# A change to a kernel

A Trainium2 kernel in raw Bass for eight cores. Each change is traced through the code before it is run; then its result is given, and at the end why.

## The inputs

From the reference program:

~~~python
D_MODEL = 1024
BATCH = 4
SEQ = 4096
DEPTH = 1
CONV_DIM = D_MODEL
CONV_GROUPS = 8
CONV_K = 3
MLSTM_HEADS = 4
MLSTM_DQK = 128
MLSTM_DV = 256
MLSTM_DIM = MLSTM_HEADS * MLSTM_DV
CHUNK = 128
D_FF = 2816
N_MOD = 6
EPS = 1e-6
IN_SIZES = (CONV_DIM, CONV_DIM, CONV_DIM,
            MLSTM_HEADS * MLSTM_DQK, MLSTM_HEADS * MLSTM_DQK,
            MLSTM_DIM, MLSTM_DIM, MLSTM_HEADS, MLSTM_HEADS,
            D_MODEL, D_MODEL)
N_IN = 3 * CONV_DIM + 2 * MLSTM_HEADS * MLSTM_DQK + 2 * MLSTM_DIM + 2 * MLSTM_HEADS + 2 * D_MODEL
F_GATE_OFFSET = 3 * CONV_DIM + 2 * MLSTM_HEADS * MLSTM_DQK + 2 * MLSTM_DIM + MLSTM_HEADS
kernel_name = "hybrid_conv_mlstm_adaln_block"
def setup_inputs(seed: int = 0) -> dict:
    key = jax.random.key(seed)
    ks = jax.random.split(key, 20)
    f32 = jnp.float32
    nrm = lambda k, shape, scale: jax.random.normal(k, shape, f32) * scale
    b_in = nrm(ks[6], (DEPTH, N_IN), 0.01)
    f_bias = jnp.linspace(3.0, 6.0, MLSTM_HEADS, dtype=f32)
    b_in = b_in.at[:, F_GATE_OFFSET:F_GATE_OFFSET + MLSTM_HEADS].add(f_bias)
    return {
        "x": nrm(ks[0], (BATCH, SEQ, D_MODEL), 1.0),
        "c": nrm(ks[1], (BATCH, D_MODEL), 1.0),
        "w_ada": nrm(ks[2], (DEPTH, D_MODEL, N_MOD * D_MODEL), 0.5 * D_MODEL ** -0.5),
        "b_ada": nrm(ks[3], (DEPTH, N_MOD * D_MODEL), 0.01),
        "g_norm_mix": 1.0 + nrm(ks[4], (DEPTH, D_MODEL), 0.05),
        "w_in": nrm(ks[5], (DEPTH, D_MODEL, N_IN), D_MODEL ** -0.5),
        "b_in": b_in,
        "conv_mix_w": nrm(ks[7], (DEPTH, CONV_K, CONV_DIM), CONV_K ** -0.5),
        "mlstm_head_g": 1.0 + nrm(ks[8], (DEPTH, MLSTM_HEADS, MLSTM_DV), 0.05),
        "w_proj_conv": nrm(ks[9], (DEPTH, CONV_DIM, D_MODEL), CONV_DIM ** -0.5),
        "w_proj_mlstm": nrm(ks[10], (DEPTH, MLSTM_DIM, D_MODEL), MLSTM_DIM ** -0.5),
        "w_out": nrm(ks[11], (DEPTH, D_MODEL, D_MODEL), D_MODEL ** -0.5),
        "g_norm_ffn": 1.0 + nrm(ks[12], (DEPTH, D_MODEL), 0.05),
        "w_up": nrm(ks[13], (DEPTH, D_MODEL, 2 * D_FF), D_MODEL ** -0.5),
        "conv_ffn_w": nrm(ks[14], (DEPTH, CONV_K, D_FF), CONV_K ** -0.5),
        "w_down": nrm(ks[15], (DEPTH, D_FF, D_MODEL), D_FF ** -0.5),
        "g_final": 1.0 + nrm(ks[16], (D_MODEL,), 0.05),
    }
~~~

## The kernel

This version passes the check below. Parts that the changes do not touch are left out, as marked.

~~~python
import numpy as np
import concourse.bass as bass
import concourse.mybir as mybir
from concourse.bass_utils import run_bass_kernel_spmd
from contextlib import ExitStack
F32 = mybir.dt.float32
BF16 = mybir.dt.bfloat16
AF = mybir.ActivationFunctionType
ALU = mybir.AluOpType
AX = mybir.AxisListType
D = 1024
DFF = 2816
# ... lines 13 to 15 left out
NFF = 22
HAL = 4
# ... lines 18 to 24 left out
PC_B, PC_ADA, PC_GMIX, PC_GFFN, PC_CW, PC_CWF, PC_GH, PC_BG, PC_FLAG, PC_C = 0, 56, 104, 112, 120, 144, 210, 218, 226, 227
NPC = 235
SH1, SH2 = 0, 24
KS = [(0, 8), (8, 8), (16, 6)]
CHUNKS = [[(C0 - HAL, HAL, 2048 - HAL)] + [(C0 + i * 128, 128, 2048 + i * 128) for i in range(8)],
# ... lines 30 to 36 stand in the diff
XSEQ = [(c * 128, PLAST if c == NPF - 1 else 128) for c in range(NPF)] + [(2048 - HAL, HAL)] + [(2048 + i * 128, 128) for i in range(8)]
XBUF = [n % 10 for n in range(NPF)] + [n % 6 for n in range(9)]
def group_of(kind, st, c):
    return next(g for g, cs in enumerate(GROUPS[kind][st]) if c in cs)
def chunks_in(st, t0, n):
    return [c for c, (a, p, _) in enumerate(CHUNKS[st]) if a < t0 + n and t0 < a + p]
def groups_in(kind, st, t0, n):
    return sorted({group_of(kind, st, c) for c in chunks_in(st, t0, n)})
def blocks_in(st, c):
    t0, p, _ = CHUNKS[st][c]
# ... lines 47 to 51 left out
def mix_orders(st):
    nb, nch = len(TBS[st]), NCH[st]
    fill, at, t = [], {}, 0.0
# ... lines 55 to 107 left out
    order = lambda v: [x for _, x in sorted(v, key=lambda e: e[0])]
    return pe, order(act), order(dve)
MIX = [mix_orders(0), mix_orders(1)]
QSEQ = [("G0", 2), ("q", 0), ("G1", 2), ("q", 1), ("G2", 2), ("q", 2), ("G3", 2), ("q", 3), ("G4", 2), ("G5", 2)]
KSEQ = [[("G0", 0), ("k", 0), ("G1", 0), ("k", 1), ("G2", 0), ("k", 2), ("G3", 0), ("k", 3), ("G4", 0), ("state", 0)],
# ... lines 113 to 128 stand in the diff
def weight_tiles():
    out = {}
    for n in (2, 3, 0, 1):
        out["ada", n] = ("w_ada", n * TW, 8, 512)
    out["k", 0] = ("w_in", IN_K, 8, 512)
    for st in range(2):
# ... lines 135 to 167 left out
WT = weight_tiles()
# ... lines 169 to 177 left out
    def up(self, fam, *key, n=1):
        self.total[fam] = self.total.get(fam, 0) + n
        self.value[(fam,) + key] = self.total[fam]
        return self.sem(fam), n
    def at(self, fam, *key):
        return self.sem(fam), (1 if self.known is None else self.known[(fam,) + key])
# ... lines 184 to 189 left out
class Banks:
    def __init__(self, known):
        self.known, self.at, self.held, self.n, self.kept = known, {}, {}, 0, set()
    def _own(self, b, name, freed):
        before = self.held.get(b)
        self.held[b] = (freed,) + name
        return [before] if before else []
    def take(self, name, freed):
        b = self.n
        while b in self.kept:
            b = (b + 1) % 8
        self.n = (b + 1) % 8
        self.at[name] = b
        return b, self._own(b, name, freed)
# ... lines 204 to 208 left out
        self.at[name] = b
# ... lines 210 to 212 left out
        self.at[name] = b
        return b, self._own(b, name, freed)
    def of(self, name):
        return 0 if self.known is None else self.known[name]
class Slots:
# ... lines 218 to 222 left out
    def before(self, n):
# ... lines 224 to 234 left out
    K = Ctx()
    K.nc = nc
    dram = lambda name, shape, kind="ExternalInput": nc.dram_tensor(name, list(shape), F32, kind=kind).ap()
    K.dr = {n: dram(n, s) for n, s in (
        ("xin", [4096, D]), ("pcol", [128, NPC]), ("bada_row", [1, 2048]), ("b_row", [1, 1536]), ("g_final", [1, D]),
        ("w_gate", [128, 64]), ("w_ada", [128, 12 * TW]), ("w_in", [128, 16 * TW]), ("w_proj_conv", [128, 2 * TW]),
        ("w_proj_mlstm", [128, 2 * TW]), ("w_out", [128, 2 * TW]), ("w_up_a", [128, 8 * DFF]), ("w_up_g", [128, 8 * DFF]),
        ("w_down", [128, 2 * 22 * 512]))}
    K.dr["y"] = dram("y", [2048, D], kind="ExternalOutput")
    with ExitStack() as es:
        K.T = Tally(nc, es, known and known["sem"])
        K.P = Banks(known and known["bank"])
        K.S = Slots(known and known["slot"])
# ... lines 248 to 254 left out
def layout(K, es):
# ... lines 256 to 258 left out
    K.identb = sb("identb", [128, 128], BF16)
    K.identf = sb("identf", [128, 128])
    K.maskf = sb("maskf", [128, 128])
    K.onesf = sb("onesf", [128, 128])
    K.onesb = sb("onesb", [128, 128], BF16)
    K.pcol = sb("pcol_t", [128, NPC])
    K.modc = sb("modc", [128, 48])
    K.G1 = sb("G1", [128, 8])
    K.G2 = sb("G2", [128, 8])
    K.bqs = sb("bqs", [128, 4])
    K.scol = sb("scol", [128, 8], BF16)
    K.scolbc = sb("scolbc", [128, 8, 128], BF16)
    K.wgate = sb("wgate", [128, 8, 8], BF16)
    K.gt1bc = sb("gt1bc", [128, D], BF16)
    K.gt2bc = sb("gt2bc", [128, D], BF16)
    K.gfinbc = sb("gfinbc", [128, D])
    K.bvbc = sb("bvbc", [128, D], BF16)
    K.C32 = sb("C32", [128, 4, 257])
    K.Cb = sb("Cb", [128, 4, 257], BF16)
    K.mcarry = sb("mcarry", [1, 4])
    K.uhalo = sb("uhalo", [128, 8, 2])
    K.ahalo = sb("ahalo", [128, NFF, 2])
    K.wslot = [sb(f"wslot{i}", [128, 8, 512], BF16) for i in range(NSLOT)]
    K.xt = [sb(f"xt{i}", [128, D])[:] for i in range(2)]
    K.xnb = [sb(f"xnb{i}", [128, D], BF16) for i in range(4)]
    K.sqj = sb("sqj", [128, D], BF16)
    K.stat = sb("stat", [128, 3 * 72])
    K.sml = [sb(f"sml{i}", [128, 12]) for i in range(2)]
    K.gmt = {n: sb("gm_" + n, [128, 64]) for n in ("abs", "e", "logf", "alpha", "b", "tmp", "wG", "sold", "dmin", "wGp")}
    K.gmr = {n: sb("gr_" + n, [1, 72]) for n in ("arow", "grow", "mb", "mp", "sold")}
    K.acol = sb("gm_acol", [128, 1])
    K.graw = sb("graw", [128, 16, 8])
    K.graws = sb("graws", [128, 9, 8])
    K.psum = es.enter_context(nc.psum_tensor("psum", [128, 8, 512], F32))
# ... lines 293 to 298 left out
    def at(region, o, shape, dt=F32):
        n = 1
        for s_ in shape[1:]:
            n *= s_
        b0 = off[region] + o
        if dt == BF16:
            v = flat[0:shape[0], b0 // 4:b0 // 4 + n // 2].bitcast(BF16)
        else:
            v = flat[0:shape[0], b0 // 4:b0 // 4 + n]
        if len(shape) == 3:
            v = v.rearrange("p (a b) -> p a b", b=shape[2])
        elif len(shape) == 4:
            v = v.rearrange("p (a b c) -> p a b c", b=shape[2], c=shape[3])
        return v
    K.hT = at("A", 0, [128, 8, NTP], BF16)
    K.sgoT = at("B", 0, [128, 8, NTP], BF16)
    K.qT = at("C", 0, [128, 4, NTP], BF16)
    K.kT = at("C", 8320, [128, 4, NTP], BF16)
    K.zT = at("C", 0, [128, 8, NTP], BF16)
    K.ktok = at("D", 0, [128, 9, 512], BF16)
    K.vaug = at("D", 9216, [128, 9, 4, 257], BF16)
    K.ycT = at("E", 0, [128, 8, NTP], BF16)
    K.x1 = at("D", 0, [128, 8, D])
    K.xt = K.xt + [at("C", i * 4096, [128, D]) for i in range(4)] + [at("A", i * 4096, [128, D]) for i in range(4)]
    K.xs = at("F", 0, [128, NTP])
    K.u = at("F", 4160, [128, NTP + 2])
    K.t3 = at("F", 8336, [128, NTP])
    K.sgf = [at("F", 0, [128, NTP]), at("F", 8336, [128, NTP])]
    K.Sm = [at("F", 12512 + i * 1024, [128, 4, 128], BF16) for i in range(2)]
    K.Xs = at("F", 14560, [128, 4, 257])
    K.sg = [at("F", i * 2080, [128, NTP], BF16) for i in range(2)]
    K.zc = [at("F", 4160 + i * 4160, [128, NTP]) for i in range(2)]
    K.badabc = at("F", 18688, [128, 512])
    K.act = ([at("B", j * 2080, [128, NTP], BF16) for j in range(8)] + [at("C", j * 2080, [128, NTP], BF16) for j in range(8)]
             + [at("F", j * 2080, [128, NTP], BF16) for j in range(6)])
    K.as_ = [at("F", 12480 + i * 4168, [128, NTP + 2]) for i in range(2)]
    K.t3f = [at("E", 16640 - 8320 + i * 4160, [128, NTP]) for i in range(2)]
    K.xnp = [at("D", i * 2048, [128, D], BF16) for i in range(13)] + [at("E", i * 2048, [128, D], BF16) for i in range(3)]
    K.kwp = at("B", 0, [128, 16, 512], BF16)
    K.hTp = [at("F", i * 8192, [128, 8, 512], BF16) for i in range(2)]
    K.MT = at("F", 0, [128, 8, 512], BF16)
    K.nsb = at("F", 16384, [128, 512])
    K.shn = [at("F", 18432 + i * 2048, [128, 512]) for i in range(2)]
    K.bkbc = at("E", 3 * 2048, [128, 512], BF16)
    def wv(key):
        _, _, kc, ncol = WT[key]
        i = K.S.place[key]
        return K.wslot[i][:].rearrange("p k n -> p (k n)")[:, 0:kc * ncol].rearrange("p (k n) -> p k n", n=ncol)
    K.wv = wv
    K.row = lambda n, c, w=1: K.gmr[n][0:1, c * 4:(c + w) * 4]
    names = ([("p", c) for c in range(NPF)] + [("f", st, i) for st in range(2) for i in range(NCH[st])]
             + [("h2", st, c) for st in range(2) for c in range(NCH[st])] + [("y", st, c) for st in range(2) for c in range(8)])
    K.stat_of = {n: i * 3 for i, n in enumerate(names)}
    seq = ([(("f", 0, i), i % 4) for i in range(9)] + [(("hm", 0, c), c % 4) for c in range(9)]
           + [(("h2", 0, c), (9 + c) % 4) for c in range(9)] + [(("f", 1, c), (18 + c) % 4) for c in range(8)]
           + [(("hm", 1, c), c % 4) for c in range(8)] + [(("h2", 1, c), (26 + c) % 4) for c in range(8)])
    K.xnb_of, K.xnb_before, held = {}, {}, {}
    for name, i in seq:
        K.xnb_of[name] = i
# ... lines 358 to 367 stand in the diff
        return ("D", st, c, 1)
    return ("tr", kind, st, group_of(kind, st, c), 7)
def pe_program(K):
    pe, T, P, S, psum = K.nc.tensor, K.T, K.P, K.S, K.psum
    def freed(olds):
        for o in olds:
            ev = T.at(*o)
            if T.new("pe", ev):
                pe.wait_ge(*ev)
    def weights(key, gated=None):
        ev = T.at(f"w{S.place[key]}", *key) if gated is None else T.at("gated", *key)
# ... lines 379 to 383 left out
        b, olds = P.take(("ada", n), "dve_out")
# ... lines 385 to 389 left out
    def ada_bcast(n):
        w = weights(("ada", n))
        b, olds = P.take(("ada", n), "dve_out")
        freed(olds)
        for k in range(8):
            ins = pe.matmul(psum[:, b, :], lhsT=K.scolbc[:, k, :], rhs=w[:, k, :], start=(k == 0), stop=(k == 7))
        ins.then_inc(*T.up("psum", "ada", n))
    def ada(n):
# ... lines 398 to 407 stand in the diff
                ins = pe.matmul(psum[:, b, c:c + p], lhsT=a[0:p, k * 128:(k + 1) * 128], rhs=K.identb[0:p, 0:p], start=True, stop=True)
                c += p
# ... lines 410 to 416 stand in the diff
        t0, n = TBS[st][i]
        b, olds = P.take(name + (i,), freed_by)
        freed(olds)
        for k in range(8):
            need_h(kind, st, t0, n, k)
            ins = pe.matmul(psum[:, b, 0:n], lhsT=w[:, k, col0:col0 + 128], rhs=K.hT[:, k, t0:t0 + n], start=(k == 0), stop=(k == 7))
        ins.then_inc(*T.up("psum", *name, i))
    def unit_h(kind, name, st, key, col0, freed_by, blocks=None):
# ... lines 425 to 434 left out
        b, olds = P.take(("kp", c), "dve_out")
# ... lines 436 to 447 left out
    def stage_gates(st):
        b, olds = P.take(("gs", st), "dve_out")
        freed(olds)
        for c, (t0, p, _) in enumerate(CHUNKS[st]):
# ... lines 452 to 454 left out
        ins.then_inc(*T.up("psum", "gs", st))
# ... lines 456 to 503 left out
        b, olds = P.take(("sn",), "dve_out")
# ... lines 505 to 520 left out
    def values(st, c, half):
        t0, p, _ = CHUNKS[st][c]
        w = weights(("v", st, half))
        b, olds = P.take(("v", st, c, half), "dve_out")
# ... lines 525 to 538 left out
    def mem_K(st, c):
        t0, p, _ = CHUNKS[st][c]
        b, olds = P.take(("K", st, c), "dve_out")
# ... lines 542 to 546 left out
    def mem_A(st, c):
        t0, p, _ = CHUNKS[st][c]
        b, olds = P.take(("S", st, c), "dve_out")
# ... lines 550 to 554 left out
    def mem_X(st, c, pair):
        t0, p, _ = CHUNKS[st][c]
        xb, olds = P.take2(("X", st, c, pair), "act_out")
        freed(olds)
        for ev in (T.at("dve_out", "v", st, c, 1), T.at("dve_out", "S", st, c), T.at("Cb", st, c)):
# ... lines 560 to 568 left out
        ev = T.at("dve_out", "K", st, c)
# ... lines 570 to 576 left out
    def mem_D(st, c, half):
        t0, p, _ = CHUNKS[st][c]
        hm = K.xnb[K.xnb_of["hm", st, c]]
        b, olds = P.take(("D", st, c, half), "dve_out")
# ... lines 581 to 649 left out
    def out_proj(st):
        for kind, c in OUT_PE[st]:
# ... lines 652 to 654 left out
            t0, p, _ = CHUNKS[st][c]
# ... lines 656 to 663 left out
                            pe.wait_ge(*ev)
                    ins = pe.matmul(psum[0:p, b, :], lhsT=K.zT[:, k, t0:t0 + p], rhs=w[:, k, :], start=(k == 0), stop=(k == 7))
                ins.then_inc(*T.up("psum", "out", st, c, i))
        for i in range(2):
# ... lines 668 to 674 stand in the diff
            blocks = (range(1), range(1, nb), range(nb))[part]
            key = ("u" + kind, st, j // 4)
            unit_h("h2", key[:1] + (st, j), st, key, (j % 4) * 128, "act_out" if kind == "a" else "dve_out", blocks)
            if part > 0 and (j % 4 == 3 or j == NFF - 1):
                S.free(key, "psum", *key[:1], st, j, nb - 1)
    def down(st):
        main = [c for c in range(NCH[st]) if CHUNKS[st][c][1] == 128]
# ... lines 682 to 741 left out
def act_program(K):
    act, T, P, psum, pcol, modc = K.nc.scalar, K.T, K.P, K.psum, K.pcol, K.modc
    def col(i):
        return pcol[:, i:i + 1]
    def norm(name, src, written, p):
        s = K.stat_of[name]
# ... lines 748 to 757 stand in the diff
        transp(("p", g), K.hTp[g % 2], 0, sum(XSEQ[c][1] for c in range(g * 4, g * 4 + 4)), K.G1, SH1)
    def group_cols(kind, st, g):
        cs = GROUPS[kind][st][g]
        return CHUNKS[st][cs[0]][0], sum(CHUNKS[st][c][1] for c in cs)
# ... lines 762 to 767 left out
    def evac(name, st, i, out, func, **kw):
        t0, n = TBS[st][i]
        act.activation(out=out[:, t0:t0 + n], in_=psum[:, P.of(name + (i,)), 0:n], func=func, **kw)._wait_ge(*T.at("psum", *name, i)).then_inc(*T.up("act_out", *name, i))
# ... lines 771 to 776 left out
    def gate_step(kind, st):
        ng = NGC[st] * 4
        gm, gr = K.gmt, K.gmr
        if kind == "G0":
            act.activation(out=gm["e"][:, 0:ng], in_=gm["abs"][:, 0:ng], func=AF.Exp, scale=-1.0)._wait_ge(*T.at("gate", "abs", st)).then_inc(*T.up("gate_act", "e", st))
            act.activation(out=gm["e"][:, 0:ng], in_=gm["e"][:, 0:ng], func=AF.Ln, bias=1.0)._wait_ge(*T.at("gate_act", "e", st)).then_inc(*T.up("gate_act", "ln", st))
        elif kind == "G1":
            act.activation(out=gr["grow"][:, 0:ng], in_=psum[0:1, P.of(("g1", st)), 0:ng], func=AF.Copy)._wait_ge(*T.at("psum", "g1", st)).then_inc(*T.up("act_out", "g1", st))
        elif kind == "G3":
            act.activation(out=gr["arow"][:, 0:ng], in_=psum[0:1, P.of(("g3", st)), 0:ng], func=AF.Copy)._wait_ge(*T.at("psum", "g3", st)).then_inc(*T.up("act_out", "g3", st))
        elif kind == "G4" and st < 2:
            act.activation(out=K.row("sold", 0, NGC[st]), in_=K.row("sold", 0, NGC[st]), func=AF.Exp)._wait_ge(*T.at("gate", "sold_in", st)).then_inc(*T.up("gate_act", "sold", st))
        elif kind == "G5":
# ... lines 790 to 792 left out
            act.activation(out=gm["sold"][:, 0:ng], in_=psum[:, P.of(("g5", st)), 0:ng], func=AF.Copy)._wait_ge(*T.at("psum", "g5", st)).then_inc(*T.up("act_out", "g5", st))
            act.activation(out=gm["wG"][:, 0:ng], in_=gm["tmp"][:, 0:ng], func=AF.Exp)._wait_ge(*T.at("gate", "tmp", st)).then_inc(*T.up("wG", st))
            act.activation(out=gm["dmin"][:, 0:ng], in_=gm["b"][:, 0:ng], func=AF.Exp, scale=-1.0)._wait_ge(*T.at("dve_out", "g4", st)).then_inc(*T.up("dmin", st))
    def prefix_state():
        for accs in PASSES:
            for _, fb in accs:
                if fb is None:
                    act.activation(out=K.nsb, in_=psum[:, P.of(("Mn",)), :], func=AF.Copy)._wait_ge(*T.at("psum", "Mn")).then_inc(*T.up("act_out", "Mn"))
                    act.wait_ge(*T.at("act_out", "Mn"))
# ... lines 802 to 804 left out
                act.activation(out=K.shn[fb % 2], in_=K.nsb, func=AF.Identity, scale=modc[:, SH1 + fb:SH1 + fb + 1]).then_inc(*T.up("shn", fb))
    def need(*evs):
        for ev in evs:
            if T.new("act", ev):
                act.wait_ge(*ev)
    def mem_Cb(st, c):
# ... lines 811 to 814 left out
        else:
            need(T.at("act_out", "g5", 1), T.at("psum", "X", 0, NCH[0] - 1, 1))
        for h in range(4):
            if c > 0:
                need(T.at("dve_out", "P", st, c - 1, h))
            ins = act.activation(out=K.Cb[:, h, :], in_=K.C32[:, h, :], func=AF.Identity, scale=K.gmt["sold"][:, c * 4 + h:c * 4 + h + 1])
        ins.then_inc(*T.up("Cb", st, c))
    def mem_X(st, c, pair):
# ... lines 823 to 829 stand in the diff
        p = CHUNKS[st][c][1]
        sm = K.sml[c % 2]
        need(T.at("d4", st, c))
        for h in range(4):
            ins = act.activation(out=K.sqj[0:p, h * 256:(h + 1) * 256], in_=K.Xs[0:p, h, 0:256], func=AF.Square, scale=sm[0:p, h:h + 1],
                                 accum_out=sm[0:p, 4 + h:5 + h])
        ins.then_inc(*T.up("s4a", st, c))
        act.activation(out=sm[0:p, 4:8], in_=sm[0:p, 4:8], func=AF.Sqrt, scale=1.0 / 256, bias=EPS)._wait_ge(*T.at("s4a", st, c)).then_inc(*T.up("s4", st, c))
    def mem_hm(st, c):
        p = CHUNKS[st][c][1]
        sm = K.sml[c % 2]
        hm = K.xnb[K.xnb_of["hm", st, c]]
# ... lines 842 to 844 left out
        ins.then_inc(*T.up("hm", st, c))
    def mix(st):
        nb = len(TBS[st])
        for kind, *a in MIX[st][1]:
# ... lines 849 to 854 left out
            elif kind == "tap2":
# ... lines 856 to 858 left out
                act.activation(out=K.t3[:, T0S[st]:NT], in_=K.u[:, 2 + T0S[st]:NT + 2], func=AF.Identity, scale=col(PC_CW + j * 3 + 2))._wait_ge(
# ... lines 860 to 864 left out
            elif a[0] == "o":
                _, j, i = a
# ... lines 867 to 869 left out
            elif a[0] == "x":
                _, j, i = a
# ... lines 872 to 876 left out
    def merge(st):
        nb = len(TBS[st])
        for j in range(8):
# ... lines 880 to 883 left out
            for i in range(nb):
                act.wait_ge(*T.at("dve_out", "pc", st, j, i))
# ... lines 886 to 896 left out
    def up_a(st, j, blocks):
        cw = PC_CWF + j * 3
        a_s, t3 = K.as_[j % 2], K.t3f[j % 2]
        if j >= 2:
            act.wait_ge(*T.at("taps_f", st, j - 2, len(TBS[st]) - 1))
        for i in blocks:
            evac(("ua", st, j), st, i, a_s[:, 2:], AF.Copy)
        e0, e1 = TBS[st][blocks[0]][0], sum(TBS[st][blocks[-1]])
        if j >= 2:
            act.wait_ge(*T.at("dve_out", "ug", st, j - 2, len(TBS[st]) - 1))
        act.activation(out=t3[:, e0:e1], in_=a_s[:, 2 + e0:2 + e1], func=AF.Identity, scale=col(cw + 2))._wait_ge(*(T.at("a", st, j) if st == 0 and blocks[0] == 0 else T.at("act_out", "ua", st, j, blocks[-1]))).then_inc(*T.up("tapf2", st, j, blocks[-1]))
# ... lines 908 to 914 stand in the diff
                up_a(st, j, (range(1), range(1, nb), range(nb))[part])
    def down(st):
        main = [c for c in range(NCH[st]) if CHUNKS[st][c][1] == 128]
        for i in range(2):
            for n, c in enumerate(main):
# ... lines 920 to 940 left out
    act.wait_ge(*T.at("xn", "p", 9))
# ... lines 942 to 947 left out
    act.wait_ge(*T.at("xn", "f", 0, 8))
# ... lines 949 to 969 left out
def dve_program(K):
    dve, T, P, psum, pcol, modc = K.nc.vector, K.T, K.P, K.psum, K.pcol, K.modc
# ... lines 972 to 978 left out
    def ada_cols(n):
        dve.tensor_tensor(out=modc[:, n * 4:n * 4 + 4], in0=psum[:, P.of(("ada", n)), 0:4], in1=pcol[:, PC_ADA + n * 4:PC_ADA + n * 4 + 4],
                          op=ALU.add)._wait_ge(*T.at("psum", "ada", n)).then_inc(*T.up("dve_out", "ada", n))
    def ada_bcast(n):
        dst, half = (K.gt1bc, n - 4) if n < 6 else (K.gt2bc, n - 10)
        dve.wait_ge(*T.at("bada", n))
        dve.tensor_tensor(out=dst[:, half * 512:(half + 1) * 512], in0=psum[:, P.of(("ada", n)), :], in1=K.badabc, op=ALU.add)._wait_ge(*T.at("psum", "ada", n)).then_inc(
# ... lines 986 to 988 left out
    def gain(n, behind):
        dst, sc0, g0 = ((K.G1, 8, PC_GMIX), (K.G2, 32, PC_GFFN))[n - 1]
        dve.scalar_tensor_tensor(out=dst[:], in0=modc[:, sc0:sc0 + 8], scalar=1.0, in1=pcol[:, g0:g0 + 8], op0=ALU.add, op1=ALU.mult)._wait_ge(*T.at("dve_out", "ada", behind)).then_inc(
# ... lines 992 to 997 left out
    def norm(name, src, dst, p, behind=None):
# ... lines 999 to 1001 left out
        dve.tensor_scalar(out=dst, in0=src, scalar1=rs, scalar2=None, op0=ALU.mult).then_inc(*T.up("xn", *name))
    def norm_xnb(name, src, p):
        before = K.xnb_before[name]
        norm(name, src, K.xnb[K.xnb_of[name]][0:p, :], p, T.at("psum", *read_by_pe(before)) if before else None)
    def norm_x(n):
        p = XSEQ[n][1]
        src = K.xt[XBUF[n]][0:p, :]
        if n < NPF:
            norm(("p", n), src, K.xnp[n][0:p, :], p)
# ... lines 1011 to 1020 stand in the diff
        transp(("p", g), K.hTp[g % 2], 0, sum(XSEQ[c][1] for c in range(g * 4, g * 4 + 4)), K.G1, SH1)
    def group_cols(kind, st, g):
        cs = GROUPS[kind][st][g]
        return CHUNKS[st][cs[0]][0], sum(CHUNKS[st][c][1] for c in cs)
# ... lines 1025 to 1030 left out
    def prefix_keys(c):
        p = XSEQ[c][1]
        dve.tensor_tensor(out=K.kwp[0:p, c, :], in0=psum[0:p, P.of(("kp", c)), :], in1=K.bkbc[0:p, :], op=ALU.add)._wait_ge(*T.at("psum", "kp", c)).then_inc(*T.up("dve_out", "kp", c))
# ... lines 1034 to 1036 left out
    def stage_gates(st):
        b = P.of(("gs", st))
        dve.wait_ge(*T.at("psum", "gs", st))
# ... lines 1040 to 1043 left out
        gate_evac(K.graws, b, c0, NCH[st], 128).then_inc(*T.up("dve_out", "gs", st))
    def gate_step(kind, st):
# ... lines 1046 to 1054 left out
        if kind == "G0":
            dve.scalar_tensor_tensor(out=v("abs"), in0=fg, scalar=-1.0, in1=fg, op0=ALU.mult, op1=ALU.max)._wait_ge(*(T.at("dve_out", "gp") if st == 2 else T.at("dve_out", "gs", st))).then_inc(*T.up("gate", "abs", st))
# ... lines 1057 to 1064 left out
        elif kind == "G2":
            dve.tensor_reduce(out=K.acol[0:ng, :], in_=psum[0:ng, P.of(("g2", st)), 0:128], axis=AX.X, op=ALU.max)._wait_ge(*T.at("psum", "g2", st)).then_inc(*T.up("gate", "g2", st))
        elif kind == "G4" and st == 2:
            dve.wait_ge(*T.at("act_out", "g3", st))
# ... lines 1069 to 1077 left out
        elif kind == "G4":
            dve.wait_ge(*T.at("act_out", "g3", st))
# ... lines 1080 to 1090 left out
            if st == 0:
                dve.tensor_scalar(out=row("sold", 1), in0=row("sold", 1), scalar1=pcol[0:1, PC_FLAG:PC_FLAG + 1], scalar2=None, op0=ALU.mult).then_inc(
# ... lines 1093 to 1130 left out
    def need(*evs):
        for ev in evs:
            if T.new("dve", ev):
                dve.wait_ge(*ev)
# ... lines 1135 to 1172 left out
    def mem_D(st, c, half):
        t0, p, _ = CHUNKS[st][c]
# ... lines 1175 to 1178 left out
    def mix(st):
        nb, t0_ = len(TBS[st]), T0S[st]
        for kind, *a in MIX[st][2]:
# ... lines 1182 to 1185 left out
            elif kind == "sgo":
                j, = a
                dve.tensor_scalar(out=K.sgoT[:, j, t0_:NT], in0=K.sgf[j % 2][:, t0_:NT], scalar1=col(PC_GH + j), scalar2=None, op0=ALU.mult)._wait_ge(
                    *T.at("act_out", "o", st, j, nb - 1)).then_inc(*T.up("sgo", st, j))
# ... lines 1190 to 1195 left out
            elif kind == "u_out":
                j, = a
                if st == 0:
                    dve.tensor_scalar(out=K.u[:, 2 + t0_:2 + t0_ + HAL], in0=K.u[:, 2 + t0_:2 + t0_ + HAL], scalar1=flag, scalar2=None, op0=ALU.mult)._wait_ge(
                        *T.at("dve_out", "c", st, j, 0)).then_inc(*T.up("u_flag", j))
                dve.tensor_copy(out=K.uhalo[:, j, :], in_=K.u[:, NT:NT + 2])._wait_ge(*T.at("dve_out", "c", st, j, nb - 1)).then_inc(*T.up("uh", st, j))
            elif kind == "taps":
# ... lines 1203 to 1205 left out
                dve.scalar_tensor_tensor(out=K.t3[:, t0_:NT], in0=K.u[:, 1 + t0_:NT + 1], scalar=col(cw + 1), in1=K.t3[:, t0_:NT], op0=ALU.mult, op1=ALU.add)._wait_ge(
                    *T.at("tap2", st, j)).then_inc(*T.up("tap1", st, j))
                dve.scalar_tensor_tensor(out=K.t3[:, t0_:NT], in0=K.u[:, t0_:NT], scalar=col(cw), in1=K.t3[:, t0_:NT], op0=ALU.mult, op1=ALU.add)._wait_ge(
# ... lines 1209 to 1224 left out
            elif a[0] == "c":
                _, j, i = a
                t0, n = TBS[st][i]
                need(T.at("act_out", "x", st, j, i))
                dve.scalar_tensor_tensor(out=K.u[:, 2 + t0:2 + t0 + n], in0=psum[:, P.of(("c", st, j, i)), 0:n], scalar=col(PC_B + 16 + j),
                                         in1=K.xs[:, t0:t0 + n], op0=ALU.add, op1=ALU.mult)._wait_ge(*T.at("psum", "c", st, j, i)).then_inc(
                    *T.up("dve_out", "c", st, j, i))
            elif a[0] == "b":
                _, j, i = a
                t0, n = TBS[st][i]
                need(T.at("taps", st, j))
                dve.scalar_tensor_tensor(out=K.ycT[:, j, t0:t0 + n], in0=psum[:, P.of(("b", st, j, i)), 0:n], scalar=col(PC_B + 8 + j),
                                         in1=K.t3[:, t0:t0 + n], op0=ALU.add, op1=ALU.mult)._wait_ge(*T.at("psum", "b", st, j, i)).then_inc(
                    *T.up("dve_out", "b", st, j, i))
    def gate_out(st, i):
        key = ("out", st, i)
        w = K.wv(key)
        need(T.at("dve_out", "ada", 4 + i))
        dve.tensor_tensor(out=w, in0=w, in1=K.gt1bc[:, i * 512:(i + 1) * 512].rearrange("p (o n) -> p o n", o=1).to_broadcast([128, 8, 512]),
                          op=ALU.mult)._wait_ge(*T.at(f"w{K.S.place[key]}", *key)).then_inc(*T.up("gated", *key))
    def gate_down(st, i, s):
# ... lines 1246 to 1248 left out
        dve.tensor_tensor(out=w, in0=w, in1=K.gt2bc[:, i * 512:(i + 1) * 512].rearrange("p (o n) -> p o n", o=1).to_broadcast([128, KS[s][1], 512]),
                          op=ALU.mult)._wait_ge(*T.at(f"w{K.S.place[key]}", *key)).then_inc(*T.up("gated", *key))
    def merge(st):
        for j in range(8):
            sg, zc = K.sg[j % 2], K.zc[j % 2]
            for i, (t0, n) in enumerate(TBS[st]):
                dve.wait_ge(*T.at("act_out", "gc", st, j, i))
                dve.tensor_tensor(out=zc[:, t0:t0 + n], in0=psum[:, P.of(("pc", st, j, i)), 0:n], in1=sg[:, t0:t0 + n], op=ALU.mult)._wait_ge(*T.at("psum", "pc", st, j, i)).then_inc(
                    *T.up("dve_out", "pc", st, j, i))
            if st == 0 and (j, 0) in ADA_MERGE:
                ada(ADA_MERGE[j, 0])
            for i, (t0, n) in enumerate(TBS[st]):
                dve.wait_ge(*T.at("act_out", "gm", st, j, i))
                dve.tensor_tensor(out=sg[:, t0:t0 + n], in0=psum[:, P.of(("pm", st, j, i)), 0:n], in1=sg[:, t0:t0 + n], op=ALU.mult)._wait_ge(*T.at("psum", "pm", st, j, i)).then_inc(
                    *T.up("dve_out", "pm", st, j, i))
# ... lines 1264 to 1271 stand in the diff
        return K.x1[:, c - 1 if st == 0 else c, :]
    def out_proj(st):
        for kind, c in OUT_DVE[st]:
            if kind == "tr":
                h2_group(st, c)
                continue
# ... lines 1278 to 1290 stand in the diff
        a_s, t3 = K.as_[j % 2], K.t3f[j % 2]
        e0, e1 = TBS[st][blocks[0]][0], sum(TBS[st][blocks[-1]])
        if blocks[0] == 0:
            dve.tensor_copy(out=a_s[:, t0_:t0_ + 2], in_=K.ahalo[:, j, :])._wait_ge(*(T.at("ah0") if st == 0 else T.at("ah", 0, j))).then_inc(*T.up("a_in", st, j))
            dve.wait_ge(*T.at("a_in", st, j))
        dve.wait_ge(*T.at("act_out", "ua", st, j, blocks[-1]))
        if st == 0 and blocks[0] == 0:
            dve.tensor_scalar(out=a_s[:, 2 + t0_:2 + t0_ + HAL], in0=a_s[:, 2 + t0_:2 + t0_ + HAL], scalar1=flag, scalar2=None, op0=ALU.mult).then_inc(
# ... lines 1299 to 1302 left out
        dve.scalar_tensor_tensor(out=t3[:, e0:e1], in0=a_s[:, 1 + e0:1 + e1], scalar=col(cw + 1), in1=t3[:, e0:e1], op0=ALU.mult, op1=ALU.add)._wait_ge(*T.at("tapf2", st, j, blocks[-1])).then_inc(
            *T.up("tapf1", st, j, blocks[-1]))
        dve.scalar_tensor_tensor(out=t3[:, e0:e1], in0=a_s[:, e0:e1], scalar=col(cw), in1=t3[:, e0:e1], op0=ALU.mult, op1=ALU.add)._wait_ge(*T.at("tapf1", st, j, blocks[-1])).then_inc(
            *T.up("taps_f", st, j, blocks[-1]))
    def up_g(st, j, blocks):
        nb = len(TBS[st])
        t3 = K.t3f[j % 2]
        for i in blocks:
            t0, n = TBS[st][i]
            need(T.at("silu", st, j, 0 if j < 2 and i == 0 else nb - 1))
            dve.tensor_tensor(out=K.act[j][:, t0:t0 + n], in0=psum[:, P.of(("ug", st, j, i)), 0:n], in1=t3[:, t0:t0 + n], op=ALU.mult)._wait_ge(
# ... lines 1314 to 1320 stand in the diff
            blocks = (range(1), range(1, nb), range(nb))[part]
            if kind == "a":
                up_a(st, j, blocks)
            else:
                up_g(st, j, blocks)
                if j in GATE_AT:
                    gate_down(st, 0, GATE_AT[j])
    def down(st):
        main = [c for c in range(NCH[st]) if CHUNKS[st][c][1] == 128]
        for i in range(2):
            for n, c in enumerate(main):
                ci = c - (1 - st)
                xv = K.x1[:, ci, :]
                dve.tensor_tensor(out=xv[:, i * 512:(i + 1) * 512], in0=psum[:, P.of(("dn", st, i, c)), :], in1=xv[:, i * 512:(i + 1) * 512], op=ALU.add)._wait_ge(*T.at("psum", "dn", st, i, c)).then_inc(
                    *T.up("dve_out", "dn", st, i, c))
                if i == 1:
# ... lines 1337 to 1340 left out
                    dve.scalar_tensor_tensor(out=xv, in0=xv, scalar=rs, in1=K.gfinbc[:], op0=ALU.mult, op1=ALU.mult).then_inc(*T.up("y", st, ci))
# ... lines 1342 to 1357 left out
    dve.tensor_scalar(out=K.bqs[:], in0=pcol[:, PC_B + 24:PC_B + 28], scalar1=QS, scalar2=None, op0=ALU.mult)._wait_ge(*T.at("pcol")).then_inc(*T.up("bqs"))
# ... lines 1359 to 1410 left out
def pool_program(K):
    pool, T, S, dr = K.nc.gpsimd, K.T, K.S, K.dr
    hold = {5: ("x", "p", 13), 6: ("x", "f", 8)}
    def weights(n):
# ... lines 1415 to 1417 left out
        if S.before(n) is not None:
            pool.wait_ge(*T.at(*S.before(n)))
        pool.dma_start(out=K.wslot[i][:].rearrange("p k n -> p (k n)")[:, 0:kc * ncol], in_=dr[name][:, t:t + kc * ncol], max_dma_last_dim=8192).then_inc(
            *T.up(f"w{i}", *key, n=16))
    pool.dma_start(out=K.wgate[:].rearrange("p k n -> p (k n)"), in_=dr["w_gate"]).then_inc(*T.up("wgate", n=16))
    for n in range(5):
        weights(n)
    pool.dma_start(out=K.bkbc, in_=dr["b_row"][:, 0:512].partition_broadcast(128)).then_inc(*T.up("bk", n=16))
# ... lines 1426 to 1433 left out
    pool.dma_start(out=K.bvbc[:], in_=dr["b_row"][:, 512:1536].partition_broadcast(128)).then_inc(*T.up("bv", n=16))
# ... lines 1435 to 1440 left out
def sp_program(K):
    sp, T, dr = K.nc.sync, K.T, K.dr
    def ask_x(n):
        row0, p = XSEQ[n]
# ... lines 1445 to 1461 stand in the diff
            sp.wait_ge(*T.at("dve_out", "M", 7))
        else:
            sp.wait_ge(*T.at("dve_out", "ada", before))
        sp.dma_start(out=K.badabc, in_=dr["bada_row"][:, row0:row0 + 512].partition_broadcast(128)).then_inc(*T.up("bada", n, n=16))
    def store(st, ci):
        r = st * 1024 + ci * 128
        sp.wait_ge(*T.at("y", st, ci))
        sp.dma_start(out=dr["y"][r:r + 128, :], in_=K.x1[:, ci, :]).then_inc(*T.up(f"y{st * 8 + ci}", st, ci, n=16))
    sp.dma_start(out=K.pcol[:], in_=dr["pcol"]).then_inc(*T.up("pcol", n=16))
    for n in range(4):
        ask_x(n)
    sp.wait_ge(*T.at(f"w{K.S.place['ada', 0]}", "ada", 0))
    for n in range(4, 10):
        ask_x(n)
    for n in range(10, NPF + 9):
        prev = n - 10 if n < NPF else (n - 6)
        sp.wait_ge(*(T.at("xn", "p", prev) if prev < NPF else T.at("xn", "f", 0, prev - NPF)))
        ask_x(n)
    sp.dma_start(out=K.gfinbc[:], in_=dr["g_final"].partition_broadcast(128)).then_inc(*T.up("gfin", n=16))
    for st in range(2):
        if st == 0:
# ... lines 1483 to 1492 stand in the diff
        for ci in range(8):
            sp.wait_ge(*T.at(f"y{st * 8 + ci}", st, ci))
def _col(v, nchunk):
    return np.asarray(v, np.float32).reshape(nchunk, 128).T
# ... lines 1497 to 1500 left out
def make_in_maps(x, c, w_ada, b_ada, g_norm_mix, w_in, b_in, conv_mix_w, mlstm_head_g, w_proj_conv, w_proj_mlstm,
# ... lines 1502 to 1534 left out
    for core in range(8):
        bi, hf = core // 2, core % 2
        xin = x[bi] if hf == 1 else np.concatenate([x[bi, 0:2048], x[bi, 0:2048]], axis=0)
# ... lines 1538 to 1557 left out
~~~

## The check

Each version is built for the chip and then run in the instruction-level simulator with its race detector on. The run must end, and the outputs must be finite and agree with the reference within bounds. A version can fail by a data race, a semaphore race, a deadlock, NaN or inf, wrong values, a read of memory that it has not written, or a refusal by the build. The simulator fills memory that was never written with NaN and refuses most reads of bytes that still belong to an earlier tile.

## Change 1, to the kernel above

~~~diff
--- before.py
+++ after.py
@@ -30,7 +30,7 @@
           [(C0 + i * 128, 128, 3072 + i * 128) for i in range(8)]]
 TBS = [[(C0 - HAL, 512), (C0 - HAL + 512, 258), (C0 - HAL + 770, 258)], [(C0, 512), (C0 + 512, 512)]]
 GROUPS = {"f": [[[0, 1, 2], [3, 4, 5], [6, 7, 8]], [[0, 1, 2, 3], [4, 5, 6, 7]]],
-          "h2": [[[0, 1, 2], [3, 4], [5, 6], [7, 8]], [[0, 1], [2, 3], [4, 5], [6, 7]]]}
+          "h2": [[[0, 1], [2, 3], [4, 5], [6, 7], [8]], [[0, 1], [2, 3], [4, 5], [6, 7]]]}
 NCH = [9, 8]
 T0S = [C0 - HAL, C0]
 NT = C0 + 1024
@@ -113,16 +113,16 @@
         [("G0", 1), ("q", 0), ("G1", 1), ("q", 1), ("G2", 1), ("q", 2), ("G3", 1), ("q", 3), ("G4", 1), ("k", 0), ("k", 1), ("k", 2), ("k", 3)]]
 NGC = {0: 9, 1: 8, 2: NPF}
 PASSES = [[(0, None), (1, 0), (2, 1), (3, 2), (4, 3)], [(5, 4), (6, 5), (7, 6), (0, 7)]]
-OUT_PE = [[("out", 0), ("out", 1), ("out", 2), ("out", 3), ("out", 4), ("tr", 0), ("out", 5), ("out", 6), ("tr", 1), ("out", 7), ("out", 8), ("tr", 2)],
+OUT_PE = [[("out", 0), ("out", 1), ("out", 2), ("out", 3), ("tr", 0), ("out", 4), ("out", 5), ("tr", 1), ("out", 6), ("out", 7), ("tr", 2), ("out", 8)],
           [("out", 0), ("out", 1), ("out", 2), ("out", 3), ("tr", 0), ("out", 4), ("out", 5), ("tr", 1), ("out", 6), ("out", 7), ("tr", 2)]]
-OUT_ACT = [[("sq", 0), ("sq", 1), ("sq", 2), ("sq", 3), ("sq", 4), ("tr", 0), ("sq", 5), ("sq", 6), ("tr", 1), ("sq", 7), ("sq", 8), ("tr", 2)],
+OUT_ACT = [[("sq", 0), ("sq", 1), ("sq", 2), ("sq", 3), ("tr", 0), ("sq", 4), ("sq", 5), ("tr", 1), ("sq", 6), ("sq", 7), ("tr", 2), ("sq", 8)],
            [("sq", 0), ("sq", 1), ("sq", 2), ("sq", 3), ("tr", 0), ("sq", 4), ("sq", 5), ("tr", 1), ("sq", 6), ("sq", 7), ("tr", 2)]]
-OUT_DVE = [[("out", 0), ("xn", 0), ("out", 1), ("out", 2), ("xn", 1), ("out", 3), ("xn", 2), ("out", 4), ("xn", 3), ("tr", 0), ("out", 5), ("xn", 4),
-            ("out", 6), ("xn", 5), ("tr", 1), ("out", 7), ("xn", 6), ("out", 8), ("xn", 7), ("tr", 2), ("xn", 8)],
+OUT_DVE = [[("out", 0), ("xn", 0), ("out", 1), ("out", 2), ("xn", 1), ("out", 3), ("xn", 2), ("tr", 0), ("out", 4), ("xn", 3), ("out", 5), ("xn", 4),
+            ("tr", 1), ("out", 6), ("xn", 5), ("out", 7), ("xn", 6), ("tr", 2), ("out", 8), ("xn", 7), ("xn", 8)],
            [("out", 0), ("out", 1), ("xn", 0), ("out", 2), ("xn", 1), ("out", 3), ("xn", 2), ("tr", 0), ("out", 4), ("xn", 3), ("out", 5), ("xn", 4),
             ("tr", 1), ("out", 6), ("xn", 5), ("out", 7), ("xn", 6), ("tr", 2), ("xn", 7)]]
-UPSEQ = ([("a", 0, 0), ("a", 1, 0), ("g", 0, 0), ("tr", 3, 0), ("g", 1, 0), ("a", 0, 1), ("a", 1, 1), ("g", 0, 1), ("a", 2, 2), ("g", 1, 1)]
-         + [u for j in range(3, NFF) for u in (("a", j, 2), ("g", j - 1, 2))] + [("g", NFF - 1, 2)])
+UPSEQ = [[("tr", g, 0) for g in gs[:-1]] + [("a", 0, 0), ("a", 1, 0), ("tr", gs[-1], 0), ("g", 0, 0), ("g", 1, 0), ("a", 0, 1), ("a", 1, 1), ("g", 0, 1), ("a", 2, 2), ("g", 1, 1)]
+         + [u for j in range(3, NFF) for u in (("a", j, 2), ("g", j - 1, 2))] + [("g", NFF - 1, 2)] for gs in ((3, 4), (3,))]
 GATE_AT = {17: 0, 19: 1, 21: 2}
 GATE_DN = {2: 0, 3: 1, 5: 2}
 FRONT_DN = {(0, 4): 0, (1, 0): 1}
@@ -358,10 +358,12 @@
         K.xnb_before[name] = held.get(i)
         held[i] = name
     K.xt_of, K.xt_before, held = {}, {}, {0: ("f", 0, 6), 1: ("f", 0, 7)}
-    for n, name in enumerate([("r", 0, c) for c in range(9)] + [("f", 1, c) for c in range(8)] + [("r", 1, c) for c in range(8)]):
+    for n, name in enumerate([("r", 0, 0)] + [("f", 1, c) for c in range(8)]):
         K.xt_of[name] = n % 2
         K.xt_before[name] = held.get(n % 2)
         held[n % 2] = name
+def tr_by(kind, k):
+    return ("act_out", "dve_out")[k // 2 % 2 if kind == "h2" else k % 2]
 def read_by_pe(name):
     kind, st, c = name
     if kind == "hm":
@@ -398,10 +400,12 @@
         (ada_bcast if n in (4, 5, 10, 11) else ada_cols)(n)
         S.free(("ada", n), "psum", "ada", n)
     def transp(tag, tiles):
+        two = tag[0] == "h2"
         for k in range(8):
-            b, olds = P.take(("tr",) + tag + (k,), "act_out" if k % 2 == 0 else "dve_out")
-            freed(olds)
-            c = 0
+            c = 256 if two and k % 2 else 0
+            if c == 0:
+                b, olds = P.take(("tr",) + tag + (k + 1 if two else k,), tr_by(tag[0], k))
+                freed(olds)
             for a, ev, p in tiles:
                 if T.new("pe", ev):
                     pe.wait_ge(*ev)
@@ -410,7 +414,7 @@
             ins.then_inc(*T.up("psum", "tr", *tag, k))
     def need_h(kind, st, t0, n, k):
         for g in groups_in(kind, st, t0, n):
-            ev = T.at("act_out" if k % 2 == 0 else "dve_out", "tr", kind, st, g, k)
+            ev = T.at(tr_by(kind, k), "tr", kind, st, g, k)
             if T.new("pe", ev):
                 pe.wait_ge(*ev)
     def proj_h(kind, name, st, w, col0, i, freed_by):
@@ -668,7 +672,7 @@
             S.free(("out", st, i), "psum", "out", st, NCH[st] - 1, i)
     def up(st):
         nb = len(TBS[st])
-        for kind, j, part in UPSEQ:
+        for kind, j, part in UPSEQ[st]:
             if kind == "tr":
                 h2_group(st, j)
                 continue
@@ -748,10 +752,14 @@
         act.activation(out=K.sqj[0:p, :], in_=src, func=AF.Square, accum_out=K.stat[0:p, s:s + 1])._wait_ge(*written).then_inc(*T.up("ssq", *name))
         act.activation(out=K.stat[0:p, s + 1:s + 2], in_=K.stat[0:p, s:s + 1], func=AF.Sqrt, scale=1.0 / D, bias=EPS)._wait_ge(*T.at("ssq", *name)).then_inc(*T.up("sd", *name))
     def transp(tag, dst, col0, n, G, sh0):
-        for k in range(0, 8, 2):
-            b = P.of(("tr",) + tag + (k,))
-            act.activation(out=dst[:, k, col0:col0 + n], in_=psum[:, b, 0:n], func=AF.Identity, bias=modc[:, sh0 + k:sh0 + k + 1],
-                           scale=G[:, k:k + 1])._wait_ge(*T.at("psum", "tr", *tag, k)).then_inc(*T.up("act_out", "tr", *tag, k))
+        two = tag[0] == "h2"
+        for k in range(8):
+            if tr_by(tag[0], k) != "act_out":
+                continue
+            last = k // 2 * 2 + 1 if two else k
+            b, c = P.of(("tr",) + tag + (last,)), 256 if two and k % 2 else 0
+            act.activation(out=dst[:, k, col0:col0 + n], in_=psum[:, b, c:c + n], func=AF.Identity, bias=modc[:, sh0 + k:sh0 + k + 1],
+                           scale=G[:, k:k + 1])._wait_ge(*T.at("psum", "tr", *tag, last)).then_inc(*T.up("act_out", "tr", *tag, k))
     def prefix_group(g):
         if g >= 2:
             act.wait_ge(*T.at("psum", "gp", g * 4 - 5))
@@ -823,7 +831,7 @@
         p = CHUNKS[st][c][1]
         xb = P.of(("X", st, c, pair))
         if c > 0:
-            need(T.at("d4a", st, c - 1))
+            need(T.at("d4a", st, c - 1), T.at("hm", st, c - 1))
         act.activation(out=K.Xs[0:p, pair * 2:pair * 2 + 2, :], in_=psum[0:p, xb:xb + 2, 0:257], func=AF.Copy)._wait_ge(
             *T.at("psum", "X", st, c, pair)).then_inc(*T.up("act_out", "X", st, c, pair))
     def mem_sq(st, c):
@@ -908,7 +916,7 @@
         act.activation(out=t3[:, e0:e1], in_=t3[:, e0:e1], func=AF.Silu)._wait_ge(*T.at("taps_f", st, j, blocks[-1])).then_inc(*T.up("silu", st, j, blocks[-1]))
     def up(st):
         nb = len(TBS[st])
-        for kind, j, part in UPSEQ:
+        for kind, j, part in UPSEQ[st]:
             if kind == "tr":
                 h2_group(st, j)
             elif kind == "a":
@@ -1011,10 +1019,14 @@
         else:
             norm_xnb(("f", 0, n - NPF), src, p)
     def transp(tag, dst, col0, n, G, sh0):
-        for k in range(1, 8, 2):
-            b = P.of(("tr",) + tag + (k,))
-            dve.tensor_scalar(out=dst[:, k, col0:col0 + n], in0=psum[:, b, 0:n], scalar1=G[:, k:k + 1], scalar2=modc[:, sh0 + k:sh0 + k + 1],
-                              op0=ALU.mult, op1=ALU.add)._wait_ge(*T.at("psum", "tr", *tag, k)).then_inc(*T.up("dve_out", "tr", *tag, k))
+        two = tag[0] == "h2"
+        for k in range(8):
+            if tr_by(tag[0], k) != "dve_out":
+                continue
+            last = k // 2 * 2 + 1 if two else k
+            b, c = P.of(("tr",) + tag + (last,)), 256 if two and k % 2 else 0
+            dve.tensor_scalar(out=dst[:, k, col0:col0 + n], in0=psum[:, b, c:c + n], scalar1=G[:, k:k + 1], scalar2=modc[:, sh0 + k:sh0 + k + 1],
+                              op0=ALU.mult, op1=ALU.add)._wait_ge(*T.at("psum", "tr", *tag, last)).then_inc(*T.up("dve_out", "tr", *tag, k))
     def prefix_group(g):
         if g >= 2:
             dve.wait_ge(*T.at("psum", "gp", g * 4 - 5))
@@ -1264,8 +1276,8 @@
                 dve.tensor_tensor(out=K.zT[:, j, t0:t0 + n], in0=sg[:, t0:t0 + n], in1=zc[:, t0:t0 + n], op=ALU.add)._wait_ge(*T.at("dve_out", "pm", st, j, i)).then_inc(*T.up("z", st, j, i))
             if st == 0 and (j, 1) in ADA_MERGE:
                 ada(ADA_MERGE[j, 1])
-            if j in (6, 7):
-                gate_out(st, j - 6)
+            if j in (5, 6):
+                gate_out(st, j - 5)
     def x1_of(st, c):
         if CHUNKS[st][c][1] < 128:
             return K.xt[K.xt_of["r", st, c]][0:HAL, :]
@@ -1278,13 +1290,12 @@
             if kind == "xn":
                 norm_xnb(("h2", st, c), x1_of(st, c), CHUNKS[st][c][1])
                 continue
-            p = CHUNKS[st][c][1]
-            xi = K.xt_of["r", st, c]
             dst = x1_of(st, c)
             for i in range(2):
-                need(T.at(f"x{xi}", "r", st, c))
-                dve.tensor_tensor(out=dst[:, i * 512:(i + 1) * 512], in0=psum[0:p, P.of(("out", st, c, i)), :], in1=K.xt[xi][0:p, i * 512:(i + 1) * 512],
-                                  op=ALU.add)._wait_ge(*T.at("psum", "out", st, c, i)).then_inc(*T.up("dve_out", "out", st, c, i))
+                need(T.at(f"r{c}", st, c))
+                v = dst[:, i * 512:(i + 1) * 512]
+                dve.tensor_tensor(out=v, in0=psum[0:CHUNKS[st][c][1], P.of(("out", st, c, i)), :], in1=v, op=ALU.add)._wait_ge(
+                    *T.at("psum", "out", st, c, i)).then_inc(*T.up("dve_out", "out", st, c, i))
     def up_a(st, j, blocks):
         nb, t0_ = len(TBS[st]), T0S[st]
         cw = PC_CWF + j * 3
@@ -1314,7 +1325,7 @@
                 *T.at("psum", "ug", st, j, i)).then_inc(*T.up("dve_out", "ug", st, j, i))
     def up(st):
         nb = len(TBS[st])
-        for kind, j, part in UPSEQ:
+        for kind, j, part in UPSEQ[st]:
             if kind == "tr":
                 h2_group(st, j)
                 continue
@@ -1445,17 +1456,25 @@
         i = XBUF[n]
         name = ("p", n) if n < NPF else ("f", 0, n - NPF)
         sp.dma_start(out=K.xt[i][0:p, :], in_=dr["xin"][row0:row0 + p, :]).then_inc(*T.up(f"x{i}", *name, n=16))
-    def load_row(kind, st, c):
-        name = (kind, st, c)
+    def load_residual(st, c):
         _, p, row0 = CHUNKS[st][c]
-        i = K.xt_of[name]
-        before = K.xt_before[name]
-        if before[0] == "r":
-            halo = CHUNKS[before[1]][before[2]][1] < 128
-            sp.wait_ge(*(T.at("xn", "h2", before[1], before[2]) if halo else T.at("dve_out", "out", before[1], before[2], 1)))
+        ci = c - (1 - st)
+        if ci < 0:
+            sp.wait_ge(*T.at("xn", "f", 0, 6))
+            dst = K.xt[0][0:p, :]
         else:
-            sp.wait_ge(*T.at("xn", *before))
-        sp.dma_start(out=K.xt[i][0:p, :], in_=dr["xin"][row0:row0 + p, :]).then_inc(*T.up(f"x{i}", *name, n=16))
+            dst = K.x1[:, ci, :]
+            if ci == 0:
+                sp.wait_ge(*T.at("psum", "P", st, NCH[st] - 1, 3))
+            elif ci == 6:
+                sp.wait_ge(*T.at("psum", "pc", st, 7, len(TBS[st]) - 1))
+        sp.dma_start(out=dst, in_=dr["xin"][row0:row0 + p, :]).then_inc(*T.up(f"r{c}", st, c, n=16))
+    def load_front(c):
+        _, p, row0 = CHUNKS[1][c]
+        i = K.xt_of["f", 1, c]
+        before = K.xt_before["f", 1, c]
+        sp.wait_ge(*(T.at("xn", "h2", 0, 0) if before[0] == "r" else T.at("xn", *before)))
+        sp.dma_start(out=K.xt[i][0:p, :], in_=dr["xin"][row0:row0 + p, :]).then_inc(*T.up(f"x{i}", "f", 1, c, n=16))
     def bada(n, before):
         row0 = (n - 4 if n < 6 else n - 10) * 512 + (0 if n < 6 else 1024)
         if before is None:
@@ -1483,10 +1502,10 @@
             for n, before in ((4, None), (5, 4), (10, 5), (11, 10)):
                 bada(n, before)
         for c in range(NCH[st]):
-            load_row("r", st, c)
+            load_residual(st, c)
         if st == 0:
             for c in range(8):
-                load_row("f", 1, c)
+                load_front(c)
         for ci in range(8):
             store(st, ci)
     for st in range(2):
~~~

### Trace

1. The diff, in order.
- `GROUPS["h2"][0]` becomes five groups, `[0,1] [2,3] [4,5] [6,7] [8]`.
- `OUT_PE/ACT/DVE[0]` are reordered; `UPSEQ` becomes one list per stage.
- `xt_of` keeps only `("r",0,0)` and `("f",1,c)`; `tr_by` is new.
- PE `transp`: for "h2", two k share one bank, at columns 0 and 256; `need_h` follows `tr_by`.
- ACT and DVE `transp`: the engine is picked per bank, with a wait on the bank's last k.
- ACT `mem_X`: an added wait on `hm` of c-1.
- `gate_out` moves from j 6,7 to j 5,6.
- DVE `out_proj`: adds in place over `x1`, waiting on the new semaphores `r{c}`.
- SP: `load_residual` fills `x1` directly and `load_front` replaces the "f" loads.

2. PSUM sharing. For k=0, `c = 0` and the bank is taken under name `(...,1)` with `tr_by("h2",0)` = act_out. For k=1, `c = 256`, there is no take, and `b` persists. k=2,3 go to dve_out, 4,5 to act_out, 6,7 to dve_out. The widest group is two chunks, 256 columns, so the odd half ends at 512, the bank's end. Group 0 is 4+128 = 132, and `[8]` is 128. For "p" and "f", `c` is always 0 and `tr_by` gives k%2, as before.

3. Can PE write the odd half while an engine reads the even half? Both evacuations wait on `T.at("psum","tr",*tag,last)` with last = k//2*2+1. The Trainium skill's PSUM page makes two engines in one bank and quadrant a collision. Here PE has finished both halves first, and one engine reads both.

4. Is the bank released too early? The owner is e.g. `("act_out","tr","h2",st,g,1)`, published by the evacuation of k=1, which follows k=0 on the same strict-FIFO engine. The name matches what `act_out` publishes. Each matmul has `start=True, stop=True`, so clearing the bank's bits when the second half starts loses no data: the PSUM page says bits are cleared, not data, and nothing accumulates there.

5. `need_h` asks for `tr_by(kind,k)` with key `(kind,st,g,k)`; the evacuating engine publishes exactly that k. `read_by_pe` still ends in 7, and PE still increments at each k.

6. Column needs, stage 0. Block 0 covers C0-4..C0+508: chunks 0..4, groups 0,1,2. Block 1 reaches C0+766: chunks 4,5,6, groups 2,3. Block 2: chunks 6,7,8, groups 3,4. `UPSEQ[0]` is tr3, a0, a1, tr4, g0, g1, then part 1. Groups 0..2 come from `out_proj`; tr4 precedes the first block-1 use. Stage 1: block 0 needs groups 0,1, block 1 needs 2,3; `gs[:-1]` is empty and tr3 follows a0 and a1. No column is read before its writer is queued.

7. Does stage 0 `out_proj` deadlock? xnb slot c waits on the reader of c-4. DVE xn4 waits for tr0 (xn0, xn1 done); xn5 likewise for chunk 1, group 0; xn6 and xn7 wait for tr1 (xn2, xn3 done before DVE's tr1); xn8 waits for tr2 (xn4, xn5 done). PE issues tr2 before out8. ACT: sq3 precedes tr0, sq5 precedes tr1, sq7 precedes tr2, so xn3, xn5, xn7 have their statistics; sq8 needs DVE out 8, which precedes xn8.

8. Banks in that order: four outs take 8 banks, tr0 takes four of them after outs 0,1 are freed, and out4, out5 take the rest. tr1 waits on tr0's evacuations, which ACT and DVE place ahead of tr1. Consumers drain in PE's order. At the start of `up`, all engines agree on tr3, a0, a1, tr4; ACT's silu waits `taps_f`, which DVE issues in `up_a` before tr4. No cycle.

9. `mem_X`'s new wait: `hm` is incremented by ACT itself. It would hang if `mem_X(c)` preceded `mem_hm(c-1)`. `MIX` and the body of `mem_hm` are left out. `Xs` is a single buffer, and `hm` is the normalised output after `mem_sq` reads `Xs`; an order with X(c) first would already have overwritten the source of hm(c-1) in the passing kernel. The printed lines point to hm(c-1) first, so the wait is satisfiable and orders the overwrite of `Xs`.

10. `x1` region. Rows are 4096 bytes. `ktok` is D 0..9216; `vaug` is 9216 + 9*4*257*2 = 27720. Rows ci 0..5 end at 24576; ci 6 is 24576..28672 and ci 7 ends at 32768, so these can cross into E, where `ycT` begins. ci 0 waits psum P of the last chunk, head 3; ci 6 waits the last `pc` matmul, the last reader of `ycT`. Matmuls complete in order by the TensorE page, so earlier chunks' reads are over too.

11. Could X of the last chunk still read `vaug` after P, if `MIX` puts it later? In stage 0 chunk 8's `vaug` is at 25664..27720, inside row 6, which waits for `pc`. In stage 1 chunk 7 is at 23608..25664, touching row 5's end, so P must follow X there. The order is in left-out lines; `mem_X` is defined before the K-dependent update and nothing printed contradicts it. Likewise `("psum","P",1,7,3)` must be published in a left-out line.

12. Stage 1 loads against stage 0 stores: both are on SP's queue, and issue order is no completion order. But stage 1 `ktok`, `vaug` and `ycT` writes overlay the same rows. The passing kernel must hold those writers behind the stores; their waits are in left-out lines. P and pc follow those writers, so SP's waits inherit the ordering.

13. Halo row. `ci = -1` for st 0, c 0: SP waits xn f 0 6, the last tenant of `xt[0]`, and writes 4 rows. `x1_of` returns `xt[0][0:HAL]`, and the add is in place with one PSUM and one SBUF input, legal on VectorE. `load_front(0)` uses slot 1 after xn f 0 7; c 1 uses slot 0 after xn h2 0 0; c 2 uses slot 1 after xn f 1 0. The parity equals the old one (n=9 was odd, n=1 is odd), and `x0`/`x1` counts stay consistent with `T.up`.

14. `r{c}`: st 0 gives 16, st 1 gives 32. The second load is issued after stage 1's P, long after DVE waited for 16, so no two DMAs share it in flight. Non-halo `dst` is `x1`, filled by the load under `r{c}` before the add. ACT's squares still wait for `out`.

15. `gate_out(0)` at j=5 and `gate_out(1)` at j=6 need `dve_out ada 4` and `ada 5` and the tile `("out",st,i)`. If `ADA_MERGE` put ada 5 after j=6, DVE would wait on itself. `ADA_MERGE`, `NSLOT` and the weight order are left out. `ada(ADA_MERGE[j,1])` runs before `gate_out` in the same j. SP's chain puts `bada` 4 and 5 ahead of 10 and 11, so ada 4 and 5 come first among the broadcast ones. Nothing printed gives a cycle, though this stays the main open point.

16. Weighing: sharing, orders, slots and counts all close. The riskiest new access is the residual DMA into `x1` over `ktok`/`vaug`/`ycT`, closed by the P wait and by `T.at("psum", "pc", st, 7, len(TBS[st]) - 1)`. The remaining risk is a deadlock from the earlier `gate_out` through unseen tables. A pass is forecast.

Verdict before the run: it passes the check (chance of passing: 75 in 100).

### Result

The version passed the check. It also gave the right result on a Trainium2 chip.

## Why change 1 passed

A near version failed with a data race:

~~~text
PsumBankConflict: PSUM bank conflict (core 0): DVE READ(psum) and the earlier PE WRITE(psum) both use PSUM bank 3, partitions 0-31, and nothing orders them: the earlier instruction is PE instruction #3203 and engine DVE is only synchronized with PE instructions through #3201.
Prior Instruction I-3786 :  PE Matmult out=[dt.float32@psum_set+1796:[[4096, 128], [1, 128]]] in=[dt.bfloat16@identb_set:[[128, 128], [1, 128]], dt.bfloat16@xnb2_set+384:[[1024, 128], [1, 128]]] start_tensor_calc=True stop_tensor_calc=True tile_size=(128, 128) tile_position=(0, 0)  update:S[s_psum]++1
[cut]
~~~

From that version to this one (the hunks that bear on the fault; 5 others are left out):

~~~diff
--- before.py
+++ after.py
@@ -757,7 +757,8 @@
             if tr_by(tag[0], k) != "act_out":
                 continue
-            b, c = P.of(("tr",) + tag + (k // 2 * 2 + 1 if two else k,)), 256 if two and k % 2 else 0
+            last = k // 2 * 2 + 1 if two else k
+            b, c = P.of(("tr",) + tag + (last,)), 256 if two and k % 2 else 0
             act.activation(out=dst[:, k, col0:col0 + n], in_=psum[:, b, c:c + n], func=AF.Identity, bias=modc[:, sh0 + k:sh0 + k + 1],
-                           scale=G[:, k:k + 1])._wait_ge(*T.at("psum", "tr", *tag, k)).then_inc(*T.up("act_out", "tr", *tag, k))
+                           scale=G[:, k:k + 1])._wait_ge(*T.at("psum", "tr", *tag, last)).then_inc(*T.up("act_out", "tr", *tag, k))
     def prefix_group(g):
         if g >= 2:
@@ -1023,7 +1024,8 @@
             if tr_by(tag[0], k) != "dve_out":
                 continue
-            b, c = P.of(("tr",) + tag + (k // 2 * 2 + 1 if two else k,)), 256 if two and k % 2 else 0
+            last = k // 2 * 2 + 1 if two else k
+            b, c = P.of(("tr",) + tag + (last,)), 256 if two and k % 2 else 0
             dve.tensor_scalar(out=dst[:, k, col0:col0 + n], in0=psum[:, b, c:c + n], scalar1=G[:, k:k + 1], scalar2=modc[:, sh0 + k:sh0 + k + 1],
-                              op0=ALU.mult, op1=ALU.add)._wait_ge(*T.at("psum", "tr", *tag, k)).then_inc(*T.up("dve_out", "tr", *tag, k))
+                              op0=ALU.mult, op1=ALU.add)._wait_ge(*T.at("psum", "tr", *tag, last)).then_inc(*T.up("dve_out", "tr", *tag, k))
     def prefix_group(g):
         if g >= 2:
~~~

The easiest place to break is the new sharing of one PSUM bank by two transposes of an "h2" group: even k at column 0, odd k at column 256. In the near version each evacuation waited on `T.at("psum", "tr", *tag, k)`. After the even k's matmuls the reader could start while PE was still writing the odd half of the same bank.

The message fits this: DVE reads bank 3, the earlier PE write is instruction #3203 to the bank, DVE is synchronized only through #3201, and the matmul's operands are `identb` and `xnb2`, as in `transp`. The output's offset is 1796; three banks of 512 come before bank 3, so it starts at 1536, so the write lies 260 columns in: the odd half's 256 plus a first tile of 4 columns, the halo chunk of group 0 in stage 0.

The rule is from the PSUM page: two engines may not touch one bank and quadrant at once, disjoint columns included. The passing lines set `last = k // 2 * 2 + 1` and wait for `last`, so PE has finished both halves, and `tr_by` gives both to one engine. PE's next use of the bank waits through `freed(olds)` on the evacuation of the odd k.

The trace in hindsight. The forecast was right, and step 3 decided it: the wait on `last` together with one engine per bank. No step is contradicted by the printed code or by the result. Some steps rested on left-out lines: 9 on `MIX`, 11 on where P stands against X, 12 on the waits that hold stage 1's writers, 15 on `ADA_MERGE` and the weight order. The result settles these for the simulator: no hang from the `hm` wait or the earlier `gate_out`, and no race from the residual loads into `x1`. The chip run adds a right result.

To carry over. When two matmul outputs are packed into one PSUM bank and share a quadrant, check that the reader of the first half waits for the write of the last half, or that PE waits for that read before it writes the last half, and that the bank's release follows the last read.
